# A change to a kernel

A Trainium2 kernel in raw Bass. Each change is traced through the code before it is run; then its result is given, and at the end why.

## The inputs

From the reference program:

~~~python
D_MODEL = 1024
BATCH = 1
SEQ = 256
DEPTH = 1
HEAD_DIM = 64
D_MIX = D_MODEL
GDN_HEADS = (D_MIX // 2) // HEAD_DIM
GDN_WIDTH = GDN_HEADS * HEAD_DIM
SWA_Q_HEADS = (D_MIX - GDN_WIDTH) // HEAD_DIM
SWA_KV_HEADS = 2
SWA_GROUP = SWA_Q_HEADS // SWA_KV_HEADS
SWA_WIDTH = SWA_Q_HEADS * HEAD_DIM
SWA_KV_WIDTH = SWA_KV_HEADS * HEAD_DIM
WINDOW = 128
CONV_WIDTH = 4
CHUNK = 64
D_FF = ((8 * D_MODEL // 3 + 255) // 256) * 256
PROJ_WIDTH = 4 * GDN_WIDTH + 2 * GDN_HEADS + SWA_WIDTH + 2 * SWA_KV_WIDTH
EPS = 1e-6
DEPTH_2 = 2
N_MIXERS = 2
N_HEADS = 16
HEAD_DIM_2 = D_MODEL // N_HEADS
CONV_WIDTH_2 = 3
BRANCHES = ((128, 1), (512, 4), (2048, 16))
NUM_BUCKETS = 32
MAX_DISTANCE = 2048
D_FF_2 = ((8 * D_MODEL // 3 + 255) // 256) * 256
NEG_INF = -1e30
_drawn_inputs = setup_inputs
def setup_inputs(seed=0):
    out = dict(first_inputs(seed))
    for name, value in second_inputs(seed + 1).items():
        if name != "x":
            out[name + "_2"] = value
    return out
def setup_inputs(seed=0):
    import zlib
    import numpy as np
    out = dict(_drawn_inputs(seed))
    spreads = {}
    factors = {'q_norm_w': 3.393, 'k_norm_w': 3.835, 'rel_bias_2': 3.025, 'sinks': 6.881}
    for name, (base, spread) in spreads.items():
        noise = np.random.default_rng([zlib.crc32(name.encode()), seed]).standard_normal(out[name].shape)
        drawn = base * np.exp(spread * noise) if base else spread * noise
        out[name] = __import__('jax').numpy.asarray(drawn.astype(out[name].dtype))
    for name, factor in factors.items():
        out[name] = (out[name] * factor).astype(out[name].dtype)
    return out
~~~

## The kernel

This version passes the check below. Parts that the changes do not touch are left out, as marked.

~~~python
from contextlib import ExitStack
import numpy as np
import concourse.bass as bass
from concourse import mybir
F32, F32R = mybir.dt.float32, mybir.dt.float32r
ALU, ACT, AX = mybir.AluOpType, mybir.ActivationFunctionType, mybir.AxisListType
P = 128
T = 256
TT = T // P
HALF = P // 2
D = 1024
KD = D // P
# ... lines 13 to 54 left out
    at, n = {}, 0
    for w in range(FFN_BASE[0]):
        n += 1
        at[w] = n
# ... lines 59 to 78 left out
    at = {w: w % 3 for w in range(FFN_BASE[0])}
# ... lines 80 to 87 left out
SLOT = slots()
# ... lines 89 to 93 left out
    out, at = {}, 0
# ... lines 95 to 108 left out
class Semaphores:
    def __init__(self, new):
        self.x_lower_loaded = new("x_lower_loaded")
        self.x_upper_loaded = new("x_upper_loaded")
        self.ada_used = new("ada_used")
        self.rows_summed = new("rows_summed")
        self.rows_copied = new("rows_copied")
# ... lines 116 to 122 left out
        self.t5_loaded = new("t5_loaded")
# ... lines 124 to 130 left out
        self.mod_ready = new("mod_ready")
# ... lines 132 to 134 left out
        self.lo_ready = new("lo_ready")
        self.block_used = new("block_used")
# ... lines 137 to 148 left out
        self.y_turned = new("y_turned")
        self.staged_act = new("staged_act")
        self.staged_dve = new("staged_dve")
        self.x_ready = new("x_ready")
        self.squared = new("squared")
        self.sumsq_ready = new("sumsq_ready")
        self.inv_ready = new("inv_ready")
# ... lines 156 to 161 stand in the diff
        self.gab_lo = new("gab_lo")
        self.gab_product = new("gab_product")
        self.gab_copied = new("gab_copied")
        self.gab_ready = new("gab_ready")
        self.gate_exp = new("gate_exp")
        self.gate_dve = new("gate_dve")
        self.gate_done = new("gate_done")
# ... lines 169 to 173 left out
        self.pad_ready = new("pad_ready")
# ... lines 175 to 247 left out
        self.t5_psum = new("t5_psum")
        self.t5_row = new("t5_row")
def build(nc, stream, x_in, consts_in, vectors_in, gab_in, t5_onehot, t5_log, rel_bias, out):
    t5_scratch = nc.dram_tensor("t5_scratch", (16, 384), F32, kind="Internal")
    with ExitStack() as ctx:
        s = Semaphores(lambda name: ctx.enter_context(nc.semaphore(name)))
        ada_landed = [ctx.enter_context(nc.semaphore(f"ada_landed{i}")) for i in range(4)]
        raw_landed = [ctx.enter_context(nc.semaphore(f"raw_landed{i}")) for i in range(RING)]
        def sb(name, shape, dt=F32, stack=ctx):
            return stack.enter_context(nc.sbuf_tensor(name, shape, dt))
# ... lines 258 to 262 left out
        nt = sb("norm_tmp", [P, KD, T])
# ... lines 264 to 269 left out
        mods = sb("mods", [P, 48])
        a1 = sb("a1", [P, 8])
# ... lines 272 to 282 left out
        def normed(n):
            return [h_parts[:, at:at + KD * T].rearrange("p (k t) -> p k t", k=KD) for at in (H_SHIFT[n], H_SHIFT[n] + KD * T)]
        h_hi, h_lo = normed(0)
# ... lines 286 to 291 left out
        ident, tri, future, headsel, ones = (const(n) for n in ("ident", "tri", "future", "headsel", "ones"))
        level_mask = [consts[:, C_AT["levels"][0] + P * i:C_AT["levels"][0] + P * (i + 1)] for i in range(NEXP + 1)]
        with ExitStack() as one:
            def p1(name, shape, dt=F32):
                return sb(name, shape, dt, one)
            kqb = p1("keys_queries", [P, 12, T])
            zT = p1("zT", [P, 4, T])
            kbgT, qdT = (p1(n, [P, 4, P]) for n in ("kbgT", "qdT"))
            kd = p1("kd", [P, 512])
            vb = p1("vb", [P, TT, 512])
            AT, X, qkT, XT = (p1(n, [P, 4, 4 * P]) for n in ("AT", "X_inv", "qkT", "XT"))
            inv_b = p1("inv_b", [P, 4 * 4 * P])
            inv_p = p1("inv_p", [P, 4 * 4 * P])
            qs = p1("qs", [P, 4, T])
            ks = p1("ks", [P, T])
# ... lines 307 to 312 stand in the diff
            gt = p1("gate_tmp", [P, 8, TT * 8])
            beta, g, Gs, coefk, coefq = (p1(n, [P, TT * 8]) for n in ("beta", "g", "Gs", "coefk", "coefq"))
            kds = p1("kds", [P, 2, 8])
            hs = p1("head_stat", [P, 3, TT * 16])
            ss = p1("swa_stat", [P, 3, TT * 10])
            os_ = p1("out_stat", [P, 3, TT * 8])
            rb = p1("rel_bias_sb", [32, 16])
            c_columns = p1("c_columns", [P, 8, 32])
        sc1 = nt[:, 0:6, :].rearrange("p a b -> p (a b)").rearrange("p (h c) -> p h c", h=4)
        eg = pT1[:, :, :].rearrange("p a b -> p (a b)")[:, 0:512].rearrange("p (a b) -> p a b", a=4)
        flat = lambda b: b.rearrange("p a b -> p (a b)")
        mod_rows = [[inv_b[:, 1024 * i + 512 * u:1024 * i + 512 * u + 512] for u in range(2)] for i in range(2)]
        ada_raw = [flat(AT), flat(qkT), flat(X), flat(kqb[:, 0:8, :])]
# ... lines 326 to 328 left out
        oh = XT[0:32, 2, 0:384]
# ... lines 330 to 335 left out
        pad = inv_p[:, 1024:1024 + 2 * 259].rearrange("p (a b) -> p a b", a=2)
# ... lines 337 to 368 left out
        A = [acc[:, 512 * i:512 * (i + 1)] for i in range(4)]
        B = [ctx.enter_context(nc.psum_tensor(f"bank{i}", [P, 512], F32)) for i in range(4, 8)]
        STAT = B[2]
# ... lines 372 to 399 left out
        shift2 = mods[:, 24:32]
# ... lines 401 to 408 left out
        def high_of(w):
            return pieces_of((w_hi, w_hi2), w)
        def low_of(w):
            return pieces_of((w_lo, w_lo2), w)
        def raw_of(r):
            return raw[:, r % RING, :].rearrange("p (k c) -> p k c", k=KD)
        def row_pieces(tiles, w, k, c):
            if SLOT[w] == 2:
                return tiles[0][:, 2, D * k + 512 * c:D * k + 512 * c + 512]
# ... lines 418 to 423 left out
        @block.sync
        def _(sp):
            def load(i):
                if i >= RING:
                    kind, n, _ = LOADS[i - RING]
                    if kind == "w":
                        sp.wait_ge(s.lo_ready, n + 1)
# ... lines 431 to 450 stand in the diff
            for i, (c, t) in enumerate(BY_TOKENS):
                if i < 3:
                    sp.wait_ge(s.staged_act, i + 1)
                else:
                    sp.wait_ge(s.staged_dve, 1)
                sp.dma_start(out[:, 4 * c:4 * c + 4, P * t:P * t + P],
                             stage[:, 4 * c:4 * c + 4, P * t:P * t + P]).then_inc(s.out_stored, 16)
            sp.wait_ge(s.out_stored, 16 * 4)
        @block.gpsimd
        def _(pool):
            pool.memset(c_columns[:, :, :], 0.0).then_inc(s.pool_zeroed, 1)
            pool.memset(zero_r[:, :].bitcast(F32), 0.0).then_inc(s.pool_zeroed, 1)
            pool.memset(pad[:, :, 0:3], 0.0).then_inc(s.pool_zeroed, 1)
# ... lines 464 to 508 left out
        def _(act):
# ... lines 510 to 517 left out
            act.dma_start(oh, t5_onehot).then_inc(s.t5_loaded, 16)
            act.dma_start(rb[:, :], rel_bias).then_inc(s.t5_loaded, 16)
            act.dma_start(t5l, t5_log).then_inc(s.t5_loaded, 16)
            def hi(w):
                r = weight_load(w)
                act.wait_ge(raw_landed[r % RING], (r // RING + 1) * 16)
                if FORMER[w] is not None:
                    act.wait_ge(s.block_used, STEP[FORMER[w]])
                act.activation(high_of(w), raw_of(r), ACT.Copy).then_inc(s.hi_ready, 1)
            def squares(n):
                link(act.activation(root_tmp[:, :], ones, ACT.Sqrt))
                for m in range(KD):
# ... lines 530 to 533 left out
                    act.activation(nt[:, m, :], x[:, m, :], ACT.Square).then_inc(s.squared, 1)
                    if n and m == KD - 3:
                        hi(FFN_BASE[0] + 1)
            def root(n):
                act.wait_ge(s.inv_ready, n + 1)
                act.activation(rms[:, :], inv[:, :], ACT.Sqrt).then_inc(s.rms_ready, 1)
                if n in (2, 4):
                    act.wait_ge(s.rstd_ready, ROWED.index(n) + 1)
                    act.activation(rrow[:, :], B[3][:, 256:512], ACT.Copy).then_inc(s.row_copied, 1)
# ... lines 543 to 552 stand in the diff
            act.activation(c_act[:, :], vecs("c"), ACT.Silu).then_inc(s.c_act, 1)
# ... lines 554 to 577 stand in the diff
                act.activation(dest[w], cacc.rearrange("p (a b) -> p a b", a=2), ACT.Silu).then_inc(s.feature_ready, 1)
                if w < 4:
                    act.wait_ge(s.feature_ready, w + 1)
                    act.activation(head_sq[w].rearrange("p (a b) -> p a b", a=2), dest[w], ACT.Square).then_inc(s.head_squared, 1)
            for w in range(6):
                hi(w + 2)
                act.wait_ge(s.block_used, w + 1)
                if w == 0:
# ... lines 586 to 592 stand in the diff
                    act.wait_ge(s.gab_product, 1)
                    act.activation(gabT, B[0][0:16, 0:T], ACT.Copy).then_inc(s.gab_copied, 1)
                if w == 2:
                    act.wait_ge(s.gate_dve, 1)
                    act.activation(gt[:, 1, :], gt[:, 0, :], ACT.Exp).then_inc(s.gate_exp, 1)
                    act.activation(gt[:, 3, :], gt[:, 2, :], ACT.Exp).then_inc(s.gate_exp, 1)
                    act.activation(gt[:, 4, 0:8], vecs("a_log"), ACT.Exp).then_inc(s.gate_exp, 1)
                    act.wait_ge(s.gate_dve, 2)
                    act.activation(gt[:, 5, :], gt[:, 7, :], ACT.Ln).then_inc(s.gate_exp, 1)
            two = lambda b: b.rearrange("p (a b) -> p a b", a=2)
            def window_queries(w):
                act.wait_ge(s.block_used, w + 1)
                act.activation(qs[:, 2 * (w - 6):2 * (w - 6) + 2, :], two(A[w % 4]), ACT.Copy).then_inc(s.proj_evac, 1)
                act.activation(head_sq[w - 2], A[w % 4], ACT.Square).then_inc(s.head_squared, 1)
            def gates(w):
                act.wait_ge(s.block_used, w + 1)
                act.activation(zT[:, 2 * (w - 9):2 * (w - 9) + 2, :], two(A[w % 4]), ACT.Copy).then_inc(s.proj_evac, 1)
# ... lines 610 to 619 left out
            act.wait_ge(s.block_used, 9)
            act.activation(ks[:, :], A[0][:, 0:256], ACT.Copy).then_inc(s.proj_evac, 1)
            act.activation(swa_vT, A[0][:, 256:512], ACT.Copy).then_inc(s.proj_evac, 1)
# ... lines 623 to 633 left out
            act.activation(vs[:, :, :].rearrange("p t c -> p (t c)"), A[3][:, 0:T], ACT.Copy).then_inc(s.v_ready, 1)
            gates(10)
            def exps(a, sc, hhs=range(4)):
                st = soft_of(a)
                act.wait_ge(s.negmax_ready, 2 * a + hhs[0] // 2 + 1 if a < 2 else a + 3)
                for hh in hhs:
                    for part, (c0, c1) in enumerate(((0, 256), (256, 384))):
                        act.activation(sc[:, hh, c0:c1], sc[:, hh, c0:c1], ACT.Exp,
                                       bias=st[:, 1, 2 * hh + part:2 * hh + part + 1],
# ... lines 643 to 651 left out
            def probs_copy(a, bank, pT):
                if a == 0:
                    act.wait_ge(s.row_scaled, 2)
                for hh in range(4):
                    act.wait_ge(s.ptrans_ready, 4 * a + hh + 1)
                    act.activation(pT[:, hh, :], bank[hh][:, 0:384], ACT.Copy).then_inc(s.ptrans_copied, 1)
            def pv_high(a, bank, dst):
                act.wait_ge(s.pv_ready, a + 1)
                act.activation(dst, bank.rearrange("p (a b) -> p a b", a=2), ACT.Copy).then_inc(s.pv_hi, 1)
            def compact_copy(l, p):
                act.wait_ge(s.xc_ready, 2 * (l - 1) + p + 1)
                act.activation(XC[:, p, :], B[2 + p][:, :], ACT.Copy).then_inc(s.xc_copied, 1)
            def below_copy(l, p):
                act.wait_ge(s.p_ready, 2 * (l - 1) + p + 1)
                act.activation(Pm[:, p, :], B[p][:, 0:256], ACT.Copy).then_inc(s.p_copied, 1)
            def corner_copy(p):
                act.wait_ge(s.p_ready, 2 * (NEXP - 1) + p + 1)
                act.activation(Pm6[p], B[p][HALF:P, :], ACT.Copy).then_inc(s.corner_copied, 1)
            def full_copy(n, gi, bank):
                act.wait_ge(s.xf_ready, n)
                act.activation(X[:, gi, :], bank[:, :], ACT.Copy).then_inc(s.xf_copied, 1)
            for gi in range(4):
                act.wait_ge(s.xtr_ready, gi + 1)
                act.activation(X[:, gi, :].rearrange("p (i lo hi) -> p i lo hi", lo=4, hi=32),
                               big(f"tr{gi}")[:, :].rearrange("p (i hi lo) -> p i lo hi", lo=4, hi=32), ACT.Copy).then_inc(s.x_copied, 1)
# ... lines 677 to 704 left out
            act.activation(u0, B[0][:, :], ACT.Copy).then_inc(s.u_copied, 1)
# ... lines 706 to 708 left out
            for par in range(2):
                rows = slice(64 * par, 64 * par + 64)
                act.activation(oT[rows, :, 0:P], B[2 + par][rows, :].rearrange("p (a b) -> p a b", a=4), ACT.Copy).then_inc(s.o_copied, 1)
            act.wait_ge(s.vn_ready, 1)
            act.activation(vn, B[0][:, :], ACT.Copy).then_inc(s.vn_copied, 1)
            act.wait_ge(s.o1_ready, 1)
            for par in range(2):
                rows = slice(64 * par, 64 * par + 64)
                act.activation(oT[rows, :, P:T], B[par][rows, :].rearrange("p (a b) -> p a b", a=4), ACT.Copy).then_inc(s.o_copied, 1)
# ... lines 718 to 721 left out
            for i in range(2):
                act.wait_ge(s.o_gated, i + 1)
                act.activation(h_hi[:, 2 * i:2 * i + 2, :], oT[:, 2 * i:2 * i + 2, :], ACT.Copy).then_inc(s.o_hi_done, 1)
            hi(14)
            hi(15)
            def silu(f, j, t):
                act.wait_ge(s.block_used, STEP[f, j, t])
# ... lines 729 to 732 left out
            def hid_high(f, j):
                act.wait_ge(s.ht_ready, JF * f + j + 1)
                act.activation(hid_parts(j)[0].rearrange("p a b -> p (a b)"), B[2][:, :], ACT.Copy).then_inc(s.hid_hi_ready, 1)
            def spread(f, half):
                act.wait_ge(s.bc_ready, f + half + 1)
                act.activation(along[:, 512 * half:512 * half + 512], B[3][:, :], ACT.Copy).then_inc(s.bc_copied, 1)
# ... lines 739 to 744 left out
            def turn(n):
                link(act.activation(root_tmp[:, :], ones, ACT.Sqrt))
                for k in range(KD):
                    act.wait_ge(s.x_turned, 4 * (n - 2) + k // 2 + 1)
                    act.activation(normed(n)[0][:, k, :], turned(n, k), ACT.Identity, scale=norm_scale[n][:, k:k + 1]).then_inc(s.h_hi_ready, 1)
# ... lines 750 to 754 left out
            def ffn(f, following):
# ... lines 756 to 761 left out
                for j in range(JF):
# ... lines 763 to 770 left out
                    if f + j == 0:
                        act.wait_ge(s.h_lo_ready, 8 * 2)
                        for i, (c, t) in enumerate(BY_FEATURES):
                            act.wait_ge(s.xt_psum, i + 1)
                            act.activation(xt[:, t, 512 * c:512 * c + 512], A[2 * c + t], ACT.Copy).then_inc(s.xt_copied, 1)
# ... lines 776 to 790 left out
            for i in range(4):
# ... lines 792 to 798 left out
                act.activation(o_hi[:, 2 * i:2 * i + 2, :], yb, ACT.Copy).then_inc(s.by_hi, 1)
# ... lines 800 to 804 left out
            for i in range(5):
# ... lines 806 to 812 left out
                if i < 4:
                    hi(w + 5)
                    hi(w + 6)
                    act.wait_ge(s.block_used, STEP[w + 2])
                    for t in range(TT):
                        act.activation(v2[:, i % 2, t, :], A[2][:, 256 * t:256 * t + 256], ACT.Copy, scale=rms[:, t:t + 1]).then_inc(s.v_scaled, 1)
# ... lines 819 to 831 left out
            for i, (c, t) in enumerate(BY_TOKENS[0:3]):
                act.wait_ge(s.y_turned, i + 1)
                act.activation(stage[:, 4 * c:4 * c + 4, P * t:P * t + P], Bs[(2, 3, 0)[i]].rearrange("p (k c) -> p k c", k=4),
                               ACT.Copy).then_inc(s.staged_act, 1)
        @block.vector
        def _(dve):
# ... lines 838 to 842 left out
            def lo(w):
                dve.wait_ge(s.hi_ready, w)
                dve.tensor_tensor(low_of(w), raw_of(weight_load(w)), high_of(w), ALU.subtract).then_inc(s.lo_ready, 1)
            def accumulate(m):
# ... lines 847 to 853 left out
                if part < 2:
# ... lines 855 to 858 left out
                    else:
                        dve.scalar_tensor_tensor(out=new, in0=raw[:, r % RING, :], scalar=c_act[:, k:k + 1],
                                                 in1=old, op0=ALU.mult, op1=ALU.add).then_inc(s.mod_accumulated, 1)
# ... lines 862 to 865 left out
                else:
                    link(dve.scalar_tensor_tensor(out=mod_acc, in0=lower, scalar=c_act[:, 2 * k:2 * k + 1],
                                                  in1=mod_acc, op0=ALU.mult, op1=ALU.add))
                dve.scalar_tensor_tensor(out=mod_acc, in0=upper, scalar=c_act[:, 2 * k + 1:2 * k + 2],
                                         in1=mod_acc, op0=ALU.mult, op1=ALU.add).then_inc(s.mod_accumulated, 1)
            def modulation(part):
# ... lines 872 to 875 left out
                ins = dve.tensor_tensor(mods[:, m0:m0 + n], mod_bank[part][:, 480:480 + n], vec[:, b0:b0 + n], ALU.add)
                if part % 2 == 0:
                    link(ins)
                    ins = dve.scalar_tensor_tensor(out=a2[:, :], in0=mods[:, 32:40], scalar=1.0, in1=vecs("norm2"),
                                                   op0=ALU.add, op1=ALU.mult)
                ins.then_inc(s.mod_ready, 1)
            def inverse_mean(n):
                dve.wait_ge(s.sumsq_ready, n + 1)
                link(dve.tensor_scalar(ms[:, :], B[3][:, 0:TT], 1.0 / D, EPS, ALU.mult, ALU.add))
# ... lines 885 to 904 stand in the diff
                rstd = B[3][:, 256:512]
                def scaled(k):
                    dve.scalar_tensor_tensor(out=nt[:, k, :], in0=x[:, k, :], scalar=a2[:, k:k + 1],
                                             in1=rstd, op0=ALU.mult, op1=ALU.mult).then_inc(s.t_ready, 1)
                def low(k):
                    dve.wait_ge(s.h_hi_ready, 8 + k + 1)
                    dve.scalar_tensor_tensor(out=normed(1)[1][:, k, :], in0=nt[:, k, :], scalar=shift2[:, k:k + 1],
                                             in1=normed(1)[0][:, k, :], op0=ALU.add, op1=ALU.subtract).then_inc(s.h_lo_ready, 1)
# ... lines 913 to 917 left out
            def residual(last):
                for m in range(KD):
                    if m < KD - 2:
                        dve.wait_ge(s.acc_tile_done, m // 2 + 1)
                    else:
                        dve.wait_ge(s.block_used, last + 1)
                    if m == 0:
                        dve.wait_ge(s.mod_ready, 5)
                    dve.scalar_tensor_tensor(out=x[:, m, :], in0=acc[:, 256 * m:256 * m + 256], scalar=gate1[:, m:m + 1], in1=x[:, m, :],
                                             op0=ALU.mult, op1=ALU.add).then_inc(s.x_ready, 1)
# ... lines 928 to 932 left out
            link(dve.tensor_scalar(b_scale[:, :], vecs("b_ada")[:, 8:16], 1.0, None, ALU.add))
            inverse_mean(0)
            dve.wait_ge(s.rstd_ready, 1)
            for k in range(KD):
                dve.tensor_tensor(nt[:, k, :], x[:, k, :], B[3][:, 256:512], ALU.mult).then_inc(s.x_scaled, 1)
            def first_lows(quarters):
                r = weight_load(0)
                for q in quarters:
                    part = slice(2 * q, 2 * q + 2)
# ... lines 942 to 966 stand in the diff
                    dve.wait_ge(s.cum_ready, 1)
                    link(dve.tensor_copy(Gs[:, :], STAT[:, 32:48]))
                    dve.tensor_tensor(kds[:, 0, :], STAT[:, 48:56], Gs[:, 0:8], ALU.subtract).then_inc(s.decay_dve, 1)
                lo(w + 2)
                if w < 6:
                    dve.wait_ge(s.pad_ready, w + 1)
                    if w:
                        dve.wait_ge(s.feature_ready, w)
                    tile0 = (4, 6, 0, 2, 8, 10)[w]
                    for mt in range(2):
                        o = cacc[:, 256 * mt:256 * mt + 256]
                        cw = V_AT["conv_w"][0] + 4 * (tile0 + mt)
                        dve.tensor_scalar(o, pad[:, mt, 0:256], vec[:, cw:cw + 1], None, ALU.mult).then_inc(s.dve_step, 1)
                        steps[0] += 1
                    for tap in range(1, 4):
                        for mt in range(2):
                            o = cacc[:, 256 * mt:256 * mt + 256]
                            cw = V_AT["conv_w"][0] + 4 * (tile0 + mt) + tap
# ... lines 985 to 1002 left out
                if w == 2:
                    dve.wait_ge(s.t5_psum, 1)
                    dve.wait_ge(s.t5_loaded, 48)
                    dve.tensor_tensor(t5r[:, :], B[1][0:16, 0:384], t5l, ALU.add).then_inc(s.t5_row, 1)
                    dve.wait_ge(s.gate_exp, 3)
                    dve.tensor_scalar(gt[:, 7, :], gt[:, 3, :], 1.0, None, ALU.add).then_inc(s.gate_dve, 1)
# ... lines 1009 to 1023 left out
            two = lambda b: b[:, :].rearrange("p (a b) -> p a b", a=2)
# ... lines 1025 to 1063 left out
            def decay(gi):
# ... lines 1065 to 1070 left out
                dve.tensor_tensor(four(DT[:, gi, :]), four(DT[:, gi, :]), future.unsqueeze(1).broadcast_to([P, 4, P]),
                                  ALU.add).then_inc(s.d_shifted, 1)
# ... lines 1073 to 1095 left out
            for gi in range(4):
                dve.wait_ge(s.x_masked, gi + 1)
                dve.tensor_tensor(four(XT[:, gi, :]), ident.unsqueeze(1).broadcast_to([P, 4, P]), four(XT[:, gi, :]),
                                  ALU.subtract).then_inc(s.xt_ready, 1)
# ... lines 1100 to 1139 left out
            def pv_low(a, bank, dst, high):
                dve.wait_ge(s.pv_hi, a + 1)
                dve.tensor_tensor(dst, bank.rearrange("p (a b) -> p a b", a=2), high, ALU.subtract).then_inc(s.pv_lo, 1)
            softmax_max(0, A, sc1, range(2))
            for l in range(1, NEXP):
                now, then = X_of[l], X_of[l + 1]
                for p in range(2):
                    dve.wait_ge(s.qt_ready, 2 * (l - 1) + p + 1)
                    for par, q in enumerate((B[p][:, 256:512], B[2 + p][:, 0:256])):
                        old, new = blocks_of_parity(now, p, par), blocks_of_parity(then, p, par)
                        if now is then:
                            dve.tensor_tensor(new[:, :, 0:HALF], old[:, :, 0:HALF], q.rearrange("p (q c) -> p q c", q=4),
                                              ALU.subtract).then_inc(s.x_updated, 1)
# ... lines 1153 to 1201 left out
            for i in range(2):
                dve.wait_ge(s.o_hi_done, i + 1)
                dve.tensor_tensor(h_lo[:, 2 * i:2 * i + 2, :], oT[:, 2 * i:2 * i + 2, :], h_hi[:, 2 * i:2 * i + 2, :],
                                  ALU.subtract).then_inc(s.o_lo_done, 1)
# ... lines 1206 to 1213 left out
            def add_piece(r, i, c, t, last):
                if i < 3:
                    dve.wait_ge(s.acc_tile_done, 3 * r + i + 1)
                else:
                    dve.wait_ge(s.block_used, STEP[last])
                piece = xt[:, t, 512 * c:512 * c + 512]
                bank = acc_of[r][2 * c + t]
                if r == 1:
# ... lines 1222 to 1225 left out
                    dve.tensor_tensor(piece, hid, piece, ALU.add).then_inc(s.xt_done, 1)
                else:
                    dve.tensor_tensor(piece, bank, piece, ALU.add).then_inc(s.xt_done, 1)
            def turn(n, last):
                def low(k):
                    dve.wait_ge(s.h_hi_ready, 8 * n + 2 * (k // 2) + 2)
                    high, low = normed(n)
                    dve.scalar_tensor_tensor(out=low[:, k, :], in0=turned(n, k), scalar=norm_scale[n][:, k:k + 1],
                                             in1=high[:, k, :], op0=ALU.mult, op1=ALU.subtract).then_inc(s.h_lo_ready, 1)
# ... lines 1235 to 1255 left out
            def hid_low(f, j):
                high, low = hid_parts(j)
                dve.wait_ge(s.hid_hi_ready, JF * f + j + 1)
                dve.tensor_tensor(low.rearrange("p a b -> p (a b)"), B[2][:, :], high.rearrange("p a b -> p (a b)"),
                                  ALU.subtract).then_inc(s.hid_lo_ready, 1)
# ... lines 1261 to 1293 left out
            for i in range(4):
# ... lines 1295 to 1301 left out
                dve.wait_ge(s.block_used, STEP[w + 1])
                link(dve.tensor_tensor(two(c_sb), two(conv_banks[i % 2][1]), both(rrow2[:, :]), ALU.mult))
                lo(w + 5)
                dve.wait_ge(s.block_used, STEP[w + 2])
                cu_in = cu[:, :, 2:T + 2]
                dve.tensor_tensor(cu_in, two(c_sb), two(conv_banks[i % 2][2]), ALU.mult).then_inc(s.cu_ready, 1)
# ... lines 1308 to 1322 left out
                dve.tensor_tensor(o_lo[:, 2 * i:2 * i + 2, :], yb, o_hi[:, 2 * i:2 * i + 2, :], ALU.subtract).then_inc(s.by_lo, 1)
# ... lines 1324 to 1330 left out
            for i in range(5):
# ... lines 1332 to 1334 left out
                if i < 4:
# ... lines 1336 to 1341 left out
                    dve.wait_ge(s.block_used, STEP[w])
# ... lines 1343 to 1349 left out
                if i < 4:
                    dve.wait_ge(s.block_used, STEP[w + 1])
                    dve.tensor_tensor(k2[:, i % 2, :, :], two(A[1]), both(rrow[:, :]), ALU.mult).then_inc(s.qk_scaled, 1)
# ... lines 1353 to 1381 left out
        def _(pe):
            def mm(o, l, r, start, stop):
                return pe.matmul(o, l, r, start=start, stop=stop, skip_group_check=True)
            def by_halves(o, l, r, start, stop):
                for par in range(2):
                    half = slice(HALF * par, HALF * par + HALF)
                    ins = mm(o[half, :], l[:, half], r, start, stop)
                return ins
            def three(o, wh, wl, xh, xl, first, last):
# ... lines 1391 to 1415 stand in the diff
                wl = low_of(w)
                order = [(k, mt) for k in range(KD) for mt in range(2)] if n is not None else \
                    [(k, mt) for mt in range(2) for k in range(KD)]
                for k, mt in order:
                    if n is not None and mt == 0:
                        if k == 2 and after_two is not None:
                            after_two()
                        pe.wait_ge(s.h_lo_ready, 8 * n + k + 1)
                    if halfway is not None and mt == 1 and k == 0:
                        halfway()
                    c = slice(P * mt, P * mt + P)
                    ins = three(bank[:, 256 * mt:256 * mt + 256], wh[:, k, c], wl[:, k, c], h_hi[:, k, :], h_lo[:, k, :],
                                k == 0 and mt == 0, k == KD - 1)
                ins.then_inc(s.block_used, 1)
            def row_block(w, oh_, ol_, k0, first=False, n=None, tiles=range(KD)):
                pe.wait_ge(s.lo_ready, w + 1)
                wh, wl = high_of(w), low_of(w)
                for m in tiles:
                    c = slice(P * (m % 2), P * (m % 2) + P)
# ... lines 1435 to 1442 left out
                if tiles[-1] == KD - 1:
                    ins.then_inc(s.block_used, 1)
            def token_rows(w, oh_, ol_, k0, banks, order=BY_FEATURES, first=False, r=None, halfway=None, before_last=None):
                pe.wait_ge(s.lo_ready, w + 1)
                for i, (c, t) in enumerate(order):
# ... lines 1448 to 1452 left out
                    bank = banks[2 * c + t] if SLOT[w] == 2 else banks[2 * c + t].rearrange("p (a b) -> p a b", a=2)
                    for k in range(2):
                        oh, ol = oh_[:, k0 + k, tok], ol_[:, k0 + k, tok]
                        wh, wl = row_pieces((w_hi, w_hi2), w, k, c), row_pieces((w_lo, w_lo2), w, k, c)
# ... lines 1457 to 1461 left out
                ins.then_inc(s.block_used, 1)
            def turn(n, half):
                pe.wait_ge(s.xt_done, 4 * (n - 2) + 2 * half + 2)
                for k in range(4 * half, 4 * half + 4):
# ... lines 1466 to 1469 left out
            def square_sums(n, m):
                pe.wait_ge(s.squared, 8 * n + m + 1)
                for t in range(TT):
                    ins = by_halves(B[3][:, t:t + 1], nt[:, m, P * t:P * t + P], ones, m == 0 and t == 0, m == KD - 1)
                return ins
            def sums(n, m0=0):
                for m in range(m0, KD):
                    ins = square_sums(n, m)
                ins.then_inc(s.sumsq_ready, 1)
            def rstd(n):
                pe.wait_ge(s.rms_ready, n + 1)
                for t in range(TT):
# ... lines 1482 to 1502 stand in the diff
                    mm(A[3], zero_r[:, 0:P], zero_r[:, :], True, True)
# ... lines 1504 to 1527 stand in the diff
                    ins = by_halves(mod_bank[part][:, 480 + j:481 + j], mod_accs[part][:, P * j:P * j + P], ones, True, True)
                if columns[-1] == (15, 15, 7, 7)[part]:
                    ins.then_inc(s.mod_summed, 1)
            def head_sums(src, tiles, col, width):
                for t in range(TT):
                    for i in range(tiles):
                        o = STAT[:, col + t * width + 2 * i:col + t * width + 2 * i + 2]
                        ins = by_halves(o, src(i, t), headsel, True, True)
                return ins
            def wait_bank(w):
                v = w - 4
                if 0 <= v < 6:
                    pe.wait_ge(s.pad_ready, v + 1)
                elif v >= 6:
# ... lines 1542 to 1562 stand in the diff
                    ins.then_inc(s.gab_ready, 1)
                if w == 4:
                    pe.wait_ge(s.masks_loaded, 16)
                    pe.wait_ge(s.gate_done, 1)
                    for t in range(TT):
                        mm(STAT[:, 32 + 8 * t:40 + 8 * t], tri, g[:, 8 * t:8 * t + 8], True, True)
                    mm(STAT[:, 48:56], ones.broadcast_to([P, P]), g[:, 0:8], True, True).then_inc(s.cum_ready, 1)
# ... lines 1570 to 1666 left out
            def scores(a, bank, q, k):
                for b in range(2):
# ... lines 1669 to 1673 left out
                    for own in (True, False):
                        for hh in (2 * b, 2 * b + 1):
# ... lines 1676 to 1678 left out
                            else:
                                mm(bank[hh][:, 256:384], q(b)[r, 0:P], k(b)[r, 0:P], True, True).then_inc(s.scores_ready, 1)
# ... lines 1681 to 1862 left out
            def gate_up(f, j, t, after_two=None):
                w, n = gate_block(f, j), 2 * f + 1
                wh, wl = pair_of((w_hi, w_hi2), w), pair_of((w_lo, w_lo2), w)
# ... lines 1866 to 1870 left out
                tok, bank = slice(P * t, P * t + P), two(B[t])
# ... lines 1872 to 1947 left out
            for i in range(5):
# ... lines 1949 to 1952 left out
                if i < 4:
# ... lines 1954 to 1958 left out
                    wh = high_of(w + 2)
                    wl = low_of(w + 2)
# ... lines 1961 to 2011 left out
def lay_out(v):
# ... lines 2013 to 2019 left out
    w_in, w_out, ada = v["w_in"][0], v["w_out"][0], v["w_ada"][0]
# ... lines 2021 to 2042 left out
    stream = []
# ... lines 2044 to 2048 left out
        k, at = n - MOD_START[part], MOD_COLS[part]
# ... lines 2050 to 2090 left out
~~~

## The check

Each version is built for the chip and then run in the instruction-level simulator with its race detector on. The run must end, and the outputs must be finite and agree with the reference within bounds. A version can fail by a data race, a semaphore race, a deadlock, NaN or inf, wrong values, a read of memory that it has not written, or a refusal by the build. The simulator fills memory that was never written with NaN and refuses most reads of bytes that still belong to an earlier tile.

## Change 1, to the kernel above

~~~diff
--- before.py
+++ after.py
@@ -156,6 +156,12 @@
         self.rms_ready = new("rms_ready")
         self.rstd_ready = new("rstd_ready")
         self.t_ready = new("t_ready")
+        self.plain_hi = new("plain_hi")
+        self.plain_lo = new("plain_lo")
+        self.plain_used = new("plain_used")
+        self.shift_hi = new("shift_hi")
+        self.shift_lo = new("shift_lo")
+        self.bias_ready = new("bias_ready")
         self.h_hi_ready = new("h_hi_ready")
         self.h_lo_ready = new("h_lo_ready")
         self.gab_hi = new("gab_hi")
@@ -307,6 +313,8 @@
             vs = p1("vs", [P, TT, P])
             pT1 = p1("probsT1", [P, 4, 384])
             second_ident = p1("second_ident", [P, HALF])
+            shift_parts = p1("shift_parts", [P, KD, 2], F32R)
+            first_bias = p1("first_bias", [P, 4])
             gab_w = p1("gab_w", [P, KD * 16])
             gab_wh = p1("gab_wh", [P, KD * 16], F32R)
             gab_wl = p1("gab_wl", [P, KD * 16], F32R)
@@ -431,20 +439,22 @@
                     else:
                         sp.wait_ge(s.mod_accumulated, n - MOD_START[1] + 1)
                 sp.dma_start(raw[:, i % RING, :], stream[LOADS[i][2]]).then_inc(raw_landed[i % RING], 16)
-            def load_ada(half, i):
-                if half:
-                    sp.wait_ge(s.ada_used, i + 1)
-                k, c = 4 * (i % 2), 512 * half + (D if i < 2 else 0)
-                sp.dma_start(ada_raw[i].rearrange("p (k c) -> p k c", k=4),
-                             stream[k:k + 4, :, c:c + 512].rearrange("k p c -> p k c")).then_inc(ada_landed[i], 16)
+            def load_ada(i):
+                if i >= 4:
+                    sp.wait_ge(s.ada_used, i - 3)
+                k, c = 4 * (i % 2), 512 * (i // 2 % 2) + (D if i < 4 else 0)
+                sp.dma_start(ada_raw[i % 4].rearrange("p (k c) -> p k c", k=4),
+                             stream[k:k + 4, :, c:c + 512].rearrange("k p c -> p k c")).then_inc(ada_landed[i % 4], 16)
             sp.dma_start(x[:, 0:4, :], x_in[:, 0:4, :]).then_inc(s.x_lower_loaded, 16)
             sp.dma_start(x[:, 4:8, :], x_in[:, 4:8, :]).then_inc(s.x_upper_loaded, 16)
-            for i in range(4):
-                load_ada(0, i)
+            load_ada(0)
+            load_ada(1)
             load(0)
+            load_ada(2)
+            load_ada(3)
             load(1)
-            for i in range(4):
-                load_ada(1, i)
+            for i in range(4, 8):
+                load_ada(i)
             sp.wait_ge(ada_landed[2], 32)
             for i in range(2, len(LOADS)):
                 load(i)
@@ -543,10 +553,7 @@
             def h_high(n, ks=range(KD)):
                 for k in ks:
                     act.wait_ge(s.t_ready, 8 * n + k + 1)
-                    if n:
-                        act.activation(normed(n)[0][:, k, :], nt[:, k, :], ACT.Identity, bias=shift2[:, k:k + 1]).then_inc(s.h_hi_ready, 1)
-                    else:
-                        act.activation(normed(n)[0][:, k, :], nt[:, k, :], ACT.Copy).then_inc(s.h_hi_ready, 1)
+                    act.activation(normed(n)[0][:, k, :], nt[:, k, :], ACT.Identity, bias=shift2[:, k:k + 1]).then_inc(s.h_hi_ready, 1)
             act.wait_ge(s.vectors_loaded, 16)
             act.wait_ge(s.pool_zeroed, 1)
             act.activation(c_columns[:, :, 0], vecs("c"), ACT.Silu).then_inc(s.c_act, 1)
@@ -554,24 +561,34 @@
             act.wait_ge(s.consts_loaded, 16)
             squares(0)
             root(0)
-            def mod_rows_copy(half, u):
-                act.wait_ge(s.ada_used, 4 * half + 2 * u + 2)
-                act.activation(mod_rows[half][u], B[u][:, :], ACT.Copy).then_inc(s.rows_copied, 1)
-            mod_rows_copy(0, 0)
+            def mod_rows_copy(q):
+                act.wait_ge(s.ada_used, 2 * q + 2)
+                act.activation(mod_rows[q // 2][q % 2], B[q % 2][:, :], ACT.Copy).then_inc(s.rows_copied, 1)
+            def plain_high(ks):
+                for k in ks:
+                    act.wait_ge(s.t_ready, k + 1)
+                    act.activation(h_hi[:, k, :], nt[:, k, :], ACT.Copy).then_inc(s.plain_hi, 1)
+            mod_rows_copy(0)
             r = weight_load(0)
             act.wait_ge(raw_landed[r % RING], (r // RING + 1) * 16)
             for q in range(4):
                 act.activation(high_of(0)[:, 2 * q:2 * q + 2, :], raw_of(r)[:, 2 * q:2 * q + 2, :], ACT.Copy).then_inc(s.first_hi, 1)
-                if q == 1:
-                    mod_rows_copy(0, 1)
+            plain_high(range(4))
+            mod_rows_copy(1)
             hi(1)
-            h_high(0, range(4))
+            plain_high(range(4, KD))
             act.dma_start(consts[:, N_FIRST:], consts_in[:, N_FIRST:]).then_inc(s.masks_loaded, 16)
             act.wait_ge(s.gab_loaded, 16)
             act.activation(gab_wh[:, :], gab_w[:, :], ACT.Copy).then_inc(s.gab_hi, 1)
-            mod_rows_copy(1, 0)
-            mod_rows_copy(1, 1)
-            h_high(0, range(4, KD))
+            mod_rows_copy(2)
+            act.wait_ge(s.mod_ready, 3)
+            act.activation(shift_parts[:, 0:4, 0], mods[:, 0:4], ACT.Copy).then_inc(s.shift_hi, 1)
+            mod_rows_copy(3)
+            act.wait_ge(s.mod_ready, 4)
+            act.activation(shift_parts[:, 4:8, 0], mods[:, 4:8], ACT.Copy).then_inc(s.shift_hi, 1)
+            act.wait_ge(s.plain_used, 1)
+            for k in range(KD):
+                act.activation(h_hi[:, k, :], nt[:, k, :], ACT.Identity, bias=mods[:, k:k + 1]).then_inc(s.h_hi_ready, 1)
             dest = [kT[:, 0:2, :], kT[:, 2:4, :], qT[:, 0:2, :], qT[:, 2:4, :], vT[:, 0:2, :], vT[:, 2:4, :]]
             def feature(w):
                 act.wait_ge(s.conv_done, w + 1)
@@ -586,7 +603,14 @@
                     act.wait_ge(s.pool_zeroed, 3)
                 if w:
                     act.wait_ge(s.conv_done, w)
-                act.activation(pad[:, :, 3:259], A[w % 4].rearrange("p (a b) -> p a b", a=2), ACT.Copy).then_inc(s.pad_ready, 1)
+                if w < 2:
+                    act.wait_ge(s.bias_ready, 1)
+                    for mt in range(2):
+                        ins = act.activation(pad[:, mt, 3:259], A[w][:, 256 * mt:256 * mt + 256], ACT.Identity,
+                                             bias=first_bias[:, 2 * w + mt:2 * w + mt + 1])
+                    ins.then_inc(s.pad_ready, 1)
+                else:
+                    act.activation(pad[:, :, 3:259], A[w % 4].rearrange("p (a b) -> p a b", a=2), ACT.Copy).then_inc(s.pad_ready, 1)
                 if w:
                     feature(w - 1)
                 if w == 0:
@@ -885,20 +909,26 @@
                 dve.reciprocal(inv[:, :], ms[:, :]).then_inc(s.inv_ready, 1)
             def first_scaled(k):
                 dve.wait_ge(s.x_scaled, k + 1)
-                dve.tensor_scalar(nt[:, k, :], nt[:, k, :], a1[:, k:k + 1], mods[:, k:k + 1], ALU.mult, ALU.add).then_inc(s.t_ready, 1)
+                dve.wait_ge(s.mod_ready, k // 4 + 1)
+                dve.tensor_scalar(nt[:, k, :], nt[:, k, :], a1[:, k:k + 1], None, ALU.mult).then_inc(s.t_ready, 1)
+            def plain_low(k):
+                dve.wait_ge(s.plain_hi, k + 1)
+                dve.tensor_tensor(h_lo[:, k, :], nt[:, k, :], h_hi[:, k, :], ALU.subtract).then_inc(s.plain_lo, 1)
             def first_low(k):
                 dve.wait_ge(s.h_hi_ready, k + 1)
-                dve.tensor_tensor(h_lo[:, k, :], nt[:, k, :], h_hi[:, k, :], ALU.subtract).then_inc(s.h_lo_ready, 1)
+                dve.scalar_tensor_tensor(out=h_lo[:, k, :], in0=nt[:, k, :], scalar=mods[:, k:k + 1],
+                                         in1=h_hi[:, k, :], op0=ALU.add, op1=ALU.subtract).then_inc(s.h_lo_ready, 1)
             def first_scales(half):
-                c, at = slice(4 * half, 4 * half + 4), 480 + 8 * half
-                dve.wait_ge(s.rows_summed, 2 * half + 1)
+                c, at = slice(4 * half, 4 * half + 4), 480 + 4 * half
+                dve.wait_ge(s.rows_summed, half + 1)
                 link(dve.tensor_tensor(a1[:, c], STAT[:, at:at + 4], b_scale[:, c], ALU.add))
                 dve.tensor_tensor(a1[:, c], a1[:, c], vecs("norm1")[:, c], ALU.mult).then_inc(s.mod_ready, 1)
             def first_shifts(half):
-                c, at = slice(4 * half, 4 * half + 4), 484 + 8 * half
-                dve.wait_ge(s.rows_summed, 2 * half + 2)
+                c, at = slice(4 * half, 4 * half + 4), 488 + 4 * half
+                dve.wait_ge(s.rows_summed, half + 3)
                 dve.tensor_tensor(mods[:, c], STAT[:, at:at + 4], vecs("b_ada")[:, c], ALU.add).then_inc(s.mod_ready, 1)
-                dve.wait_ge(s.mod_ready, 2 * half + 2)
+                dve.wait_ge(s.shift_hi, half + 1)
+                dve.tensor_tensor(shift_parts[:, c, 1], mods[:, c], shift_parts[:, c, 0], ALU.subtract).then_inc(s.shift_lo, 1)
             def h_parts_2():
                 dve.wait_ge(s.rstd_ready, 2)
                 dve.wait_ge(s.mod_ready, 6)
@@ -942,25 +972,30 @@
                     dve.wait_ge(s.first_hi, q + 1)
                     dve.tensor_tensor(low_of(0)[:, part, :], raw_of(r)[:, part, :], high_of(0)[:, part, :],
                                       ALU.subtract).then_inc(s.first_lo if q < 3 else s.lo_ready, 1)
+            first_lows((0, 1))
             first_scales(0)
-            first_lows((0, 1))
-            first_shifts(0)
             for k in range(4):
                 first_scaled(k)
                 if k:
-                    first_low(k - 1)
-            first_low(3)
+                    plain_low(k - 1)
+            plain_low(3)
             first_lows((2, 3))
+            first_scales(1)
+            for k in range(4, KD):
+                first_scaled(k)
+                if k > 4:
+                    plain_low(k - 1)
+            plain_low(KD - 1)
             lo(1)
             dve.wait_ge(s.gab_hi, 1)
             dve.tensor_tensor(gab_wl[:, :], gab_w[:, :], gab_wh[:, :], ALU.subtract).then_inc(s.gab_lo, 1)
-            first_scales(1)
+            first_shifts(0)
             first_shifts(1)
-            for k in range(4, KD):
-                first_scaled(k)
-                if k > 4:
-                    first_low(k - 1)
-            first_low(KD - 1)
+            dve.wait_ge(s.plain_used, 1)
+            for k in range(KD):
+                first_low(k)
+            dve.wait_ge(s.block_used, 2)
+            dve.tensor_reduce(first_bias[:, :], A[3][:, 0:8].rearrange("p (n two) -> p n two", two=2), AX.X, ALU.add).then_inc(s.bias_ready, 1)
             for w in range(6):
                 if w == 5:
                     dve.wait_ge(s.masks_loaded, 16)
@@ -1391,25 +1426,31 @@
                 mm(o, wh, xh, first, False)
                 mm(o, wh, xl, False, False)
                 return mm(o, wl, xh, False, last)
-            def column_half(w, bank, ks, after_one=None):
-                if w or ks[0]:
-                    pe.wait_ge(s.lo_ready, w + 1)
+            def column_half(w, bank, ks):
                 wh = high_of(w)
                 wl = low_of(w)
+                if w:
+                    pe.wait_ge(s.lo_ready, w + 1)
                 for k in ks:
-                    if k == 1 and after_one is not None:
-                        after_one()
                     if w == 0 and k in (0, 2, 4):
                         pe.wait_ge(s.first_lo, k // 2 + 1)
                     elif w == 0 and k == 6:
                         pe.wait_ge(s.lo_ready, 1)
-                    pe.wait_ge(s.h_lo_ready, k + 1)
+                    pe.wait_ge(s.plain_lo, k + 1)
                     for mt in range(2):
                         c = slice(P * mt, P * mt + P)
                         ins = three(bank[:, 256 * mt:256 * mt + 256], wh[:, k, c], wl[:, k, c], h_hi[:, k, :], h_lo[:, k, :],
                                     k == 0 and mt == 0, k == KD - 1)
-                if ks[-1] == KD - 1:
-                    ins.then_inc(s.block_used, 1)
+                return ins
+            def shift_products(w, ks):
+                wh, wl = high_of(w), low_of(w)
+                pe.wait_ge(s.shift_lo, ks[-1] // 4 + 1)
+                for k in ks:
+                    for mt in range(2):
+                        c, o = slice(P * mt, P * mt + P), A[3][:, 4 * w + 2 * mt:4 * w + 2 * mt + 2]
+                        mm(o, wh[:, k, c], shift_parts[:, k, :], w + k + mt == 0, False)
+                        ins = mm(o, wl[:, k, c], shift_parts[:, k, :], False, k == KD - 1)
+                return ins
             def column_block(w, bank, n=None, halfway=None, after_two=None):
                 pe.wait_ge(s.lo_ready, w + 1)
                 wh = high_of(w)
@@ -1482,21 +1523,21 @@
                     ins = mm(B[3][:, 256 + P * t:256 + P * t + P], rms[:, t:t + 1].broadcast_to([P, P]), ident, True, True)
                 ins.then_inc(s.rstd_ready, 1)
             two = lambda b: b[:, :].rearrange("p (a b) -> p a b", a=2)
-            def ada(half, i):
-                pe.wait_ge(ada_landed[i], 16 * (half + 1))
-                if half and i % 2 == 0:
-                    pe.wait_ge(s.rows_copied, 1 + i // 2)
+            def ada(i):
+                pe.wait_ge(ada_landed[i % 4], 16 * (i // 4 + 1))
+                if i >= 4 and i % 2 == 0:
+                    pe.wait_ge(s.rows_copied, i // 2 - 1)
                 for k in range(4):
-                    ins = mm(B[i // 2][32 * k:32 * k + 32, :], c_columns[:, 4 * (i % 2) + k, :],
-                             ada_raw[i][:, 512 * k:512 * k + 512], i % 2 == 0, i % 2 == 1)
+                    ins = mm(B[i // 2 % 2][32 * k:32 * k + 32, :], c_columns[:, 4 * (i % 2) + k, :],
+                             ada_raw[i % 4][:, 512 * k:512 * k + 512], i % 2 == 0, i % 2 == 1)
                 ins.then_inc(s.ada_used, 1)
-            def row_sums(half, u):
-                pe.wait_ge(s.rows_copied, 2 * half + u + 1)
-                if half + u:
-                    pe.wait_ge(s.mod_ready, 2 * half + u)
+            def row_sums(q):
+                pe.wait_ge(s.rows_copied, q + 1)
+                if q:
+                    pe.wait_ge(s.mod_ready, q)
                 for j in range(4):
-                    at = 480 + 8 * half + 4 * u + j
-                    ins = mm(STAT[:, at:at + 1], mod_rows[half][u][:, P * j:P * j + P], ones, True, True)
+                    at = 480 + 4 * q + j
+                    ins = by_halves(STAT[:, at:at + 1], mod_rows[q // 2][q % 2][:, P * j:P * j + P], ones, True, True)
                 ins.then_inc(s.rows_summed, 1)
             def warm(n):
                 for _ in range(n):
@@ -1504,24 +1545,32 @@
             pe.wait_ge(s.consts_loaded, 16)
             pe.wait_ge(s.c_act, 1)
             pe.wait_ge(s.pool_zeroed, 2)
-            ada(0, 0)
+            ada(0)
             sums(0)
-            ada(0, 1)
+            ada(1)
             rstd(0)
-            ada(0, 2)
             pe.wait_ge(s.x_scaled, 1)
-            row_sums(0, 0)
-            ada(0, 3)
-            warm(4)
-            row_sums(0, 1)
+            row_sums(0)
             warm(6)
             column_half(0, A[0], range(4))
-            ada(1, 0)
-            ada(1, 1)
-            ada(1, 2)
-            row_sums(1, 0)
-            ada(1, 3)
-            column_half(1, A[1], range(4), lambda: row_sums(1, 1))
+            ada(2)
+            ada(3)
+            warm(2)
+            row_sums(1)
+            warm(6)
+            column_half(0, A[0], range(4, KD))
+            ada(4)
+            column_half(1, A[1], range(4))
+            ada(5)
+            row_sums(2)
+            column_half(1, A[1], range(4, KD)).then_inc(s.plain_used, 1)
+            ada(6)
+            shift_products(0, range(4))
+            ada(7)
+            shift_products(1, range(4))
+            row_sums(3)
+            shift_products(0, range(4, KD)).then_inc(s.block_used, 1)
+            shift_products(1, range(4, KD)).then_inc(s.block_used, 1)
             def modulation(part, columns=range(16)):
                 pe.wait_ge(s.mod_accumulated, MOD_START[part + 1] - MOD_START[1])
                 for j in columns:
@@ -1542,21 +1591,18 @@
                     pe.wait_ge(s.proj_evac, v - 5)
             def project(w, halfway=None):
                 wait_bank(w)
-                if w < 2:
-                    column_half(w, A[w], range(4, KD))
-                else:
-                    column_block(w, A[w % 4], halfway=halfway)
-            for w in range(6):
+                column_block(w, A[w % 4], halfway=halfway)
+            pe.wait_ge(s.gab_lo, 1)
+            for k in range(KD):
+                pe.wait_ge(s.h_lo_ready, k + 1)
+                a, b = gab_wh[:, 16 * k:16 * k + 16], gab_wl[:, 16 * k:16 * k + 16]
+                ins = three(B[0][0:16, 0:T], a, b, h_hi[:, k, :], h_lo[:, k, :], k == 0, k == KD - 1)
+            ins.then_inc(s.gab_product, 1)
+            pe.wait_ge(s.t5_loaded, 48)
+            mm(B[1][0:16, 0:384], rb[:, :], oh, True, True).then_inc(s.t5_psum, 1)
+            for w in range(2, 6):
                 project(w)
-                if w == 0:
-                    pe.wait_ge(s.gab_lo, 1)
-                    for k in range(KD):
-                        a, b = gab_wh[:, 16 * k:16 * k + 16], gab_wl[:, 16 * k:16 * k + 16]
-                        ins = three(B[0][0:16, 0:T], a, b, h_hi[:, k, :], h_lo[:, k, :], k == 0, k == KD - 1)
-                    ins.then_inc(s.gab_product, 1)
-                    pe.wait_ge(s.t5_loaded, 48)
-                    mm(B[1][0:16, 0:384], rb[:, :], oh, True, True).then_inc(s.t5_psum, 1)
-                if w == 1:
+                if w == 2:
                     pe.wait_ge(s.gab_copied, 1)
                     for t in range(TT):
                         ins = pe.transpose(STAT[:, 16 * t:16 * t + 16], gabT[:, P * t:P * t + P], ident[0:16, 0:16])
~~~

### Trace

1. Hunks in order.
   - Semaphores: six new names.
   - SBUF: `shift_parts` [P,8,2] F32R (64 B per partition) and `first_bias` [P,4] (16 B).
   - SP: `load_ada(i)` for i = 0..7, with the scale halves first, interleaved with `load(0)` and `load(1)`.
   - ACT: `h_high` loses its n=0 branch. `mod_rows_copy(q)`, `plain_high`, the shift copies and a second write of `h_hi` arrive. The pad copy for w<2 adds `first_bias`.
   - DVE: `first_scaled` only multiplies. `plain_low` is new, `first_low` adds the shift, `first_scales`/`first_shifts` are renumbered, and a `tensor_reduce` of `A[3]` is added.
   - PE: `column_half` uses plain h. `shift_products` writes `A[3][:, 0:8]`. `ada`, `row_sums` and the prologue are reordered. The gab product moves before the loop, the loop starts at 2, and the transposes move to w == 2.

2. Ada loads. Columns are `512 * (i // 2 % 2) + (D if i < 4 else 0)`: i=0,1 give D; 2,3 give D+512; 4,5 give 0; 6,7 give 512. Thus q=0,1 are scales and q=2,3 are shifts. Is a buffer reloaded too early? Load 4 waits `ada_used` 1 (`ada(0)` read buffer 0), and load 7 waits 4. The PE waits 16 or 32 on `ada_landed[i % 4]`, and each buffer's second load starts only after its first was consumed, so 16 and 32 are unambiguous.

3. Banks of `ada`: `B[i // 2 % 2]`. i=4 restarts B[0] after `rows_copied` 1, and i=6 restarts B[1] after `rows_copied` 2. ACT copy q waits `ada_used` 2q+2, that is 2, 4, 6, 8. No PE write meets an ACT read in one bank.

4. `row_sums(q)` writes STAT columns 480+4q in two 64-row halves, so all 128 rows are written. DVE reads 480 and 484 for scales after `rows_summed` 1 and 2, and 488 and 492 for shifts after 3 and 4. The PE write q=1 waits `mod_ready` 1, q=2 waits 2, q=3 waits 3, so each follows the previous DVE read of that bank. `mod_ready` still totals 4, which suits the later wait for 5.

5. DVE dependences. Does `first_scaled` see `a1`? It waits `mod_ready` k//4+1: 1 for k=0..3, 2 for k=4..7, and it also waits `x_scaled` k+1. In `first_scales` the read after write is linked. `plain_low(k)` waits `plain_hi` k+1, which itself needed `t_ready` k+1. In `first_shifts(0)` the mods write gives `mod_ready` 3; ACT waits 3, copies, gives `shift_hi` 1; DVE waits that before reading mods. Half 1 does the same with 4 and 2.

6. Prologue liveness, traced across engines.
   - PE `ada(0)`, `ada(1)`, then row sum 0 needs copy 0. DVE's `first_lows((0, 1))` needs `first_hi` 2, which ACT gives after copy 0. Scales 0 then give `t_ready` 1..4, `plain_hi` 4 and `plain_lo` 4.
   - `column_half(0, range(4))` waits `first_lo` 1 and 2. `ada(2)`, `ada(3)` lead to ACT copy 1, row sum 1, scales 1, `t_ready` 5..8, and the upper half, which waits `first_lo` 3 and `lo_ready` 1. Both come from `first_lows((2, 3))`, issued before scales 1.
   - `column_half(1, ...)` waits `lo_ready` 2 from `lo(1)`, which needs `hi(1)`, issued by ACT before `plain_high(range(4, KD))`.
   - `ada(5)` gives `ada_used` 6, copy 2, row sum 2, shifts 0, `shift_lo` 1. `ada(7)` gives copy 3, row sum 3, shifts 1, `shift_lo` 2.
   No circular wait appears. If block 1 sat at load 2 (the table is left out), it would wait for load 6, which needs only `ada_used` 3, reached without `hi(1)`.

7. Overwriting plain h. ACT rewrites `h_hi` after `plain_used` 1, carried by the last matmul of `column_half(1, range(4, KD))`; the Trainium skill's tensor engine page says matmuls complete in program order, so every plain read is over. `plain_lo` 8 was also met, so DVE's plain reads are over. ACT has waited `mod_ready` 4, so its bias is written. `first_low` waits `plain_used` and `h_hi_ready` k+1. `nt` stays unshifted, and nt + mods − h_hi is the correct low part.

8. `shift_products` accumulation. Do the interleaved groups in one bank destroy each other? Start is true only for `w + k + mt == 0`. The Trainium skill's PSUM page says such a matmul clears the bits of the whole bank over its quadrants, and that later groups in other columns then overwrite first. The warm matmuls left bits set in `A[3]`, but the last `warm(6)` precedes this start. Columns are 0:2, 2:4, 4:6, 6:8, disjoint. k runs 0..3 then 4..7 for each w. Both `wh` and `wl` multiply both shift parts, and summing each pair gives W·shift.

9. Operand rules. `shift_parts` is F32R, written by an ACT copy and a DVE subtract into F32R, so both parts are converted on write; each moving slice is two contiguous elements. `tensor_reduce` has one PSUM input and an SBUF output, [P,4,2] to [P,4]. Its positional order `AX.X, ALU.add` cannot be compared, since other calls are left out.

10. Could project(3) write `A[3]` while DVE still reduces it? `wait_bank(3)` has v = −1 and shows no wait. But `column_block` waits `lo_ready` 4, given by `lo(3)` in DVE trip w=1. Trip w=0 waits `pad_ready` 1, whose ACT writer waited `bias_ready` 1. The chain reduce → bias_ready → pad_ready → lo(3) → project(3) orders the read first. Project(2) uses `A[2]`.

11. Pad with bias. Trip 0 reads `A[0]` after `block_used` 1 and `bias_ready` 1; trip 1 reads `A[1]` after `block_used` 2 and `conv_done` 1. Bias columns 2w+mt are 0,1,2,3, matching the reduction. The left zeros are untouched, as convolution padding needs. Only the mt=1 instruction increments `pad_ready`: is the mt=0 write covered? The ScalarE queue is described as strict FIFO, and neither instruction reads the other's result. In-order finishing is the natural model, though issue order alone does not state it; this is the residual doubt.

12. `block_used` 1 and 2 now come from the last shift products, after all reads of weights 0 and 1, so slot reuse by blocks 3 and 4 stays guarded. `feature(0)` writes `kqb` after `block_used` 1, which follows `ada(7)`'s read of that memory.

13. Gab product: B[0] was last read by ACT copy 2, covered by `row_sums(3)` waiting `rows_copied` 4; B[1] by copy 3 likewise. Each k waits `h_lo_ready` k+1. The w=2 transposes wait `gab_copied` 1, which ACT gives in trip 0. Project(2) before them needs only `lo_ready` 3, from DVE trip 0 before its pad wait. Where DVE waits for `gab_ready` is left out; it has to come after `lo(2)`.

14. Weighing: counts, banks and values agree on every printed path. The riskiest access is project(3) overwriting `A[3]`, closed by `pe.wait_ge(s.lo_ready, w + 1)` through DVE's `pad_ready` wait. The single increment for two pad writes is the smaller doubt. The forecast is a pass.

Verdict before the run: it passes the check (chance of passing: 82 in 100).

### Result

The version passed the check.

## Why change 1 passed

A near version deadlocked:

~~~text
DeadlockException: Deadlock detected!
simulate(): machine quiescent with 53 timeline(s) still parked — deadlock:
  core 0 I-1863: parked on SemWait { wait: SyncWait { sync_type: semaphore, id: 153, ant_name: Some("shift_summed"), wait_mode: sem_ge_imm, wait_value: Some(1), wait_reg: None }, receive_overhead_ns: 7 }
  core 0 I-3720: parked on SemWait { wait: SyncWait { sync_type: semaphore, id: 124, ant_name: Some("lo_ready"), wait_mode: sem_ge_imm, wait_value: Some(3), wait_reg: None }, receive_overhead_ns: 29 }
[cut]
~~~

From that version to this one:

~~~diff
--- before.py
+++ after.py
@@ -162,5 +162,4 @@
         self.shift_hi = new("shift_hi")
         self.shift_lo = new("shift_lo")
-        self.shift_summed = new("shift_summed")
         self.bias_ready = new("bias_ready")
         self.h_hi_ready = new("h_hi_ready")
@@ -996,5 +995,5 @@
             for k in range(KD):
                 first_low(k)
-            dve.wait_ge(s.shift_summed, 1)
+            dve.wait_ge(s.block_used, 2)
             dve.tensor_reduce(first_bias[:, :], A[3][:, 0:8].rearrange("p (n two) -> p n two", two=2), AX.X, ALU.add).then_inc(s.bias_ready, 1)
             for w in range(6):
~~~

The bias reduction reads `A[3]`, which the shift products fill, so DVE must wait for PE, and on an increment that exists. Here `dve.wait_ge(s.block_used, 2)` is met by `shift_products(0, range(4, KD)).then_inc(s.block_used, 1)` and the same increment on `shift_products(1, range(4, KD))`. Both are issued before PE needs anything from after the reduction. Matmuls complete in program order (Trainium skill, TensorE page), so value 2 also covers all earlier products.

The near version waited with `dve.wait_ge(s.shift_summed, 1)`. Between the two versions only the declaration and this wait differ. The passing version declares no `shift_summed`, so no shared line, printed or left out, can increment it; the semaphore stayed at 0. The message shows I-1863 parked on `shift_summed` at value 1, which the code makes DVE. DVE therefore never reached `lo(w + 2)` with w = 0, which supplies the third `lo_ready`. I-3720, parked on `lo_ready` at 3, is likely PE's `project(2)`, whose `column_block` waits `w + 1`. The deciding rule, from the code: a `wait_ge` for 1 or more on a semaphore that stays at 0 because nothing increments it never ends.

On a chip. No chip run of this version is shown, and a pass in the simulator leaves that open.

The trace in hindsight. The forecast was right. No step's conclusion is false here, but step 6 understates one wait: SP issues `load_ada(7)`, which waits `ada_used` 4, before `load(2)`, so a block at load 2 would need 4 and not only 3. `ada(3)` supplies it without `hi(1)`, so the conclusion stands. Step 12 came closest to the deciding fact: `block_used` 1 and 2 come from the last shift products. It was used for weight slots and `kqb`, not for the reduction. No step quotes `dve.wait_ge(s.block_used, 2)`. Step 10 orders the reduction before the next `A[3]` write, and step 6's liveness walk ends before the reduction, so the real risk was only partly closed. The pass settles, for the check only, step 9's argument order, step 11's single `pad_ready` increment and step 13's `gab_ready` wait in left-out lines. Step 6's load slot and step 12's `feature(0)` destination also rested on left-out tables or views.

To carry over. When a change adds a cross-engine read of PSUM behind a new wait, find the instruction that increments that exact semaphore, count it to the waited value, and check that it is issued before its engine needs anything from after the wait.
